# A change to a kernel

A Trainium2 kernel in raw Bass. Each change is traced through the code before it is run; then its result is given, and at the end why.

## The inputs

From the reference program:

~~~python
D_MODEL = 1024
BATCH = 1
SEQ = 512
DEPTH = 2
EPS = 1e-6
NEG_INF = -1e30
FORCED_SCORE = 1e9
NSA_HEADS = 8
NSA_KV_GROUPS = 2
NSA_HEAD_DIM = 64
CMP_BLOCK = 32
CMP_STRIDE = 16
CMP_HIDDEN = 256
SEL_BLOCK = 64
SEL_TOP_N = 16
WINDOW = 512
NSA_Q_BLOCK = 64
MLA_HEADS = 8
MLA_Q_RANK = 256
MLA_KV_RANK = 128
MLA_NOPE_DIM = 64
MLA_ROPE_DIM = 32
MLA_V_DIM = 64
ROPE_THETA = 10000.0
ATTN_Q_BLOCK = 128
REL_BUCKETS = 32
REL_MAX_DIST = 128
CONV_WIDTH = 3
D_FF = 2816
N_EXPERTS = 8
TOP_K = 2
D_FF_EXPERT = 1408
MOE_ROW_BLOCK = 256
NSA_Q_W = NSA_HEADS * NSA_HEAD_DIM
NSA_KV_W = NSA_KV_GROUPS * NSA_HEAD_DIM
NSA_GATE_W = NSA_HEADS * 3
EVEN_IN_SIZES = (NSA_Q_W,) + (NSA_KV_W,) * 6 + (NSA_GATE_W, MLA_Q_RANK, MLA_KV_RANK, MLA_ROPE_DIM)
EVEN_IN_W = sum(EVEN_IN_SIZES)
MIX_OUT_W = NSA_HEADS * NSA_HEAD_DIM + MLA_HEADS * MLA_V_DIM
DEPTH_2 = 1
CHUNK = 64
D_MIX = D_MODEL
LRU_WIDTH = D_MIX // 4
LRU_HEADS = 4
LRU_HEAD_DIM = LRU_WIDTH // LRU_HEADS
CONV_WIDTH_2 = 4
def setup_inputs(seed=0):
    out = dict(first_inputs(seed))
    for name, value in second_inputs(seed + 1).items():
        if name != "x":
            out[name + "_2"] = value
    return out
def setup_inputs(seed=0):
    import zlib
    import numpy as np
    out = dict(_drawn_inputs(seed))
    spreads = {}
    factors = {'nsa_q_norm': 6.854,
     'nsa_k_norm': 3.498,
     'mla_cq_norm': 3.376,
     'mla_ckv_norm': 3.224,
     'mla_q_norm': 4.216,
     'mla_k_norm': 4.639,
     'moe_b_router': 2.858,
     'norm1_g_2': 3.114,
     'lru_ba_2': 64.0,
     'lru_bx_2': 22.343,
     'lru_norm_g_2': 15.873,
     'fox_qnorm_g_2': 7.646,
     'fox_knorm_g_2': 7.891,
     'fox_norm_g_2': 14.781,
     'rwkv_w2_2': 8.0,
     'rwkv_a0_2': 5.802,
     'rwkv_kk_2': 145.45,
     'rwkv_ka_2': 6.065,
     'rwkv_ln_g_2': 33.444,
     'rwkv_ln_b_2': 35.089,
     'norm2_g_2': 3.843,
     'router_gb_2': 36.051,
     'router_eb_2': 37.465,
     'conv_b_2': 2.739}
    for name, (base, spread) in spreads.items():
        noise = np.random.default_rng([zlib.crc32(name.encode()), seed]).standard_normal(out[name].shape)
        drawn = base * np.exp(spread * noise) if base else spread * noise
        out[name] = jnp.asarray(drawn.astype(out[name].dtype))
    for name, factor in factors.items():
        out[name] = (out[name] * factor).astype(out[name].dtype)
    return out
~~~

## The kernel

This version passes the check below. Parts that the changes do not touch are left out, as marked.

~~~python
import math
from contextlib import ExitStack, contextmanager
import numpy as np
import concourse.bass as bass
from concourse import mybir
F32 = mybir.dt.float32
F32R = mybir.dt.float32r
ALU = mybir.AluOpType
ACT = mybir.ActivationFunctionType
AX = mybir.AxisListType
P = 128
SEQ, DM = 512, 1024
NT = SEQ // P
KD = DM // P
# ... lines 15 to 17 left out
def stage(nc, name, sems):
    handles = {s: nc.alloc_semaphore(f"{name}_{s}") for s in sems.split()}
    with nc.Block(name=name, no_gpsimd_drain=True) as block:
        yield block, handles
    nc.clear_and_free_semaphores(list(handles.values()))
    nc.all_engine_barrier(sem_only=True)
class Steps:
    def __init__(self, eng, sem):
        self.eng, self.sem, self.n = eng, sem, 0
    def __call__(self, ins):
        self.n += 1
        ins.then_inc(self.sem, 1)
# ... lines 30 to 43 stand in the diff
            @block.sync
            def _(sp):
# ... lines 46 to 53 stand in the diff
            for t in range(NT):
                nc.scalar.activation(xs[:, t], x[:, t], ACT.Copy, scale=ss[:, 3, t:t + 1]).then_inc(s["scaled"], 1)
            if ahead is not None:
# ... lines 57 to 67 stand in the diff
            if clear is not None:
                clear()
            if gain_loaded is not None:
                dve.wait_ge(*gain_loaded)
            for t in range(NT):
                dve.wait_ge(s["turned"], t + 1)
                for h in range(2):
                    g = bcast(gain[:, 4 * h:4 * h + 4].unsqueeze(2), [P, 4, P])
                    nc.vector.tensor_tensor(xnT[:, 4 * h:4 * h + 4, t * P:(t + 1) * P],
# ... lines 77 to 83 stand in the diff
                    ins = nc.tensor.transpose(PS[:, 2 * t + k // 4, (k % 4) * P:(k % 4 + 1) * P],
                                              xs[:, t].rearrange("p (m k) -> p k m", k=KD)[:, k], C.ident[:, :])
                ins.then_inc(s["turned"], 1)
# ... lines 87 to 99 stand in the diff
        @block.gpsimd
        def _(pool):
            constants(Steps(pool, s["made"]))
        def half(t, h):
# ... lines 104 to 112 stand in the diff
                act.wait_ge(s["turned"], t + 1)
                for h in ((0, 1) if t < 2 else (0,)):
                    ins = nc.scalar.activation(*half(t, h), ACT.Copy)
# ... lines 116 to 127 stand in the diff
            dve.wait_ge(s["rstd"], 1)
            dve.wait_ge(*loaded)
            for t in range(NT):
                nc.vector.scalar_tensor_tensor(out=xs[:, t], in0=x[:, t], scalar=ss[:, 3, t:t + 1], in1=gain,
                                               op0=ALU.mult, op1=ALU.mult).then_inc(s["scaled"], 1)
            for t in (2, 3):
                dve.wait_ge(s["turned"], t + 1)
                nc.vector.tensor_copy(*half(t, 1)).then_inc(s["placed_v"], 1)
            for a in range(2):
                dve.wait_ge(s["logit"], 2 * a + 2)
                nc.vector.tensor_copy(lg[:, 2 * a * P:(2 * a + 2) * P], PS[0:n, 6 + a, 0:2 * P]).then_inc(s["kept"], 1)
# ... lines 139 to 142 left out
        def _(pe):
# ... lines 144 to 151 left out
            def logits(t):
                pe.wait_ge(s["placed_a"], t + 1)
                if t >= 2:
                    pe.wait_ge(s["placed_v"], t - 1)
                for k in range(KD):
                    ins = nc.tensor.matmul(PS[0:n, 6 + t // 2, t % 2 * P:(t % 2 + 1) * P], w[:, k], xnT[:, k, t * P:(t + 1) * P], start=k == 0, stop=k == KD - 1)
                ins.then_inc(s["logit"], 1)
# ... lines 159 to 166 stand in the diff
                logits(t - 1)
            logits(NT - 1)
# ... lines 169 to 171 left out
def products(nc, C, name, jobs, ready=None, chained=False, loads=None):
    with stage(nc, name, "made taken steps") as (block, s):
        PS = C.PS
# ... lines 175 to 191 left out
            steps = Steps(dve, s["steps"])
# ... lines 193 to 199 left out
def norm_features(nc, C, name, groups, eps=EPS):
# ... lines 201 to 203 left out
    with ExitStack() as mem, stage(nc, name, "squared summed logged rstd steps normed") as (block, s):
        sq = mem.enter_context(nc.sbuf_tensor(name + "_sq", [P, 4, SEQ], F32))
        rs = mem.enter_context(nc.sbuf_tensor(name + "_rs", [P, 2 * B, SEQ], F32))
        tt = mem.enter_context(nc.sbuf_tensor(name + "_tt", [P, 2, SEQ], F32))
        ec = mem.enter_context(nc.sbuf_tensor(name + "_eps", [P, 1], F32))
        PS = C.PS
# ... lines 210 to 225 left out
                    nc.gpsimd.tensor_tensor(sq[rows, m % 4, 0:n], src, src, ALU.mult).then_inc(s["squared"], 1)
# ... lines 227 to 255 left out
            step = Steps(dve, s["steps"])
# ... lines 257 to 280 left out
def attention(nc, C, name, pairs, loads=None, beside=None):
# ... lines 282 to 289 left out
        PS = C.PS
# ... lines 291 to 387 left out
                nc.vector.tensor_tensor(at, at, bias[:, :, wb - w:wb], ALU.add).then_inc(s["biased"], 1)
# ... lines 389 to 423 left out
def split_product(nc, out, left, right, start, stop):
    (lh, ll), (rh, rl) = left, right
    nc.tensor.matmul(out, lh, rl, start=start, stop=False)
    nc.tensor.matmul(out, ll, rh, start=False, stop=False)
    return nc.tensor.matmul(out, lh, rh, start=False, stop=stop)
def low_alias(nc, name, shape):
    size = 4 * math.prod(shape[1:])
    return nc.alloc_sbuf_tensor_at(name, shape, F32R, offset=nc.sbuf_base - size)
def f32(ap):
    return ap.bitcast(F32)
def load_projection(sp, w, source, come, ks):
    for k in ks:
        sp.dma_start(w[k], source[:, k]).then_inc(come[k], 16)
def load_head_pairs(sp, w, source, come, ks):
    half = SEQ // HD // 2
    for k in ks:
# ... lines 440 to 447 stand in the diff
        outs = [(t, h) for t in range(NT) for h in range(2)]
# ... lines 449 to 473 stand in the diff
                dve.wait_ge(s["y_high"], k + 1)
                nc.vector.tensor_tensor(yL[:, k], yT[:, k], f32(yH[:, k]), ALU.subtract).then_inc(s["y_split"], 1)
                dve.wait_ge(s["w_high"], k + 1)
                nc.vector.tensor_tensor(wL[k], w[k], f32(wH[:, k]), ALU.subtract).then_inc(s["w_split"], 1)
# ... lines 478 to 484 stand in the diff
    with ExitStack() as mem, stage(nc, name, "made taken steps x_high x_split high split") as (block, s):
        if wH is None:
            wH = mem.enter_context(nc.sbuf_tensor(name + "_wH", [P, RH, KD, P], F32R))
        PS = C.PS
# ... lines 489 to 534 left out
            steps = Steps(dve, s["steps"])
# ... lines 536 to 558 left out
def gated_parts(nc, C, name, xnT, x, parts, F, wg, wu, wd):
# ... lines 560 to 567 left out
    with ExitStack() as mem:
        def sb(n, shape, dt=F32R):
            return mem.enter_context(nc.sbuf_tensor(name + n, shape, dt))
# ... lines 571 to 578 left out
        PS = C.PS
# ... lines 580 to 582 left out
        def first_pieces(sp):
            for c in range(UR):
                load_up(sp, 0, c)
        def first_high(act):
            for c in range(2):
# ... lines 588 to 594 stand in the diff
            def load_down(e, d):
# ... lines 596 to 608 left out
        def _(pe):
# ... lines 610 to 612 left out
            for e in range(parts):
# ... lines 614 to 624 left out
                for d in range(ND):
# ... lines 626 to 629 left out
                    for t in range(NT):
                        if c == 0:
                            pe.wait_ge(s["y_taken"], e * 8 + d // NF * NT + t + 1)
                        tok = slice(t * P, (t + 1) * P)
# ... lines 634 to 721 left out
class RouteTiles:
    def __init__(self, nc, mem, name, NC, NE, NW, OVER, V):
        def sb(n, shape, dt=F32):
            return mem.enter_context(nc.sbuf_tensor(name + n, shape, dt))
        self.nc, self.NE, self.CAP, self.OVER, self.NC, self.V = nc, NE, P + OVER, OVER, NC, V
# ... lines 727 to 731 left out
        self.x_come = nc.alloc_semaphore(name + "_x_come")
    def constants(self, mem, name, n):
        def sb(s, shape):
            return mem.enter_context(self.nc.sbuf_tensor(name + s, shape, F32))
        self.before, self.qi, self.slot, self.token = sb("_before", [P, P]), sb("_qi", [P, 16]), sb("_slot", [P, self.CAP]), mem.enter_context(self.nc.sbuf_tensor(name + "_token", [P, NT, 2], F32R))
# ... lines 737 to 755 left out
def plan_passes(nc, C, name, tiles, hits, token_rows, kept, pick, weigh, exps, busy, weights=None, token_weights=None, ring=None):
    Q, NC, NE, CAP, OVER, V = 16, len(hits), tiles.NE, tiles.CAP, tiles.OVER, tiles.V
    table, dests = tiles.table, tiles.dests
    def sb(n, shape, m):
        return m.enter_context(nc.sbuf_tensor(name + n, shape, F32))
# ... lines 761 to 769 left out
        PS = C.PS
# ... lines 771 to 816 left out
            step = Steps(dve, s["steps"])
# ... lines 818 to 918 left out
        self.loaded = [nc.alloc_semaphore(f"{name}_loaded{r}") for r in range(self.R)]
# ... lines 920 to 931 left out
        flat, come = self.w[:, i % self.R, 0:self.size(i)], self.loaded[i % self.R]
# ... lines 933 to 938 left out
        src = (self.wg if kind == "gate" else self.wu)(e, c)[:, n * self.HK:(n + 1) * self.HK]
# ... lines 940 to 948 left out
def sorted_passes(nc, C, name, x, xnT, ring, tiles, Q, NE, F, NW, OVER, V, least, weights, store_tile=None):
    table, dests, ids, x_come = tiles.table, tiles.dests, tiles.ids, tiles.x_come
    NF, HK, chunks, items = ring.NF, ring.HK, ring.chunks, ring.items
    R, AHEAD, CUT, size, w = ring.R, ring.AHEAD, ring.CUT, ring.size, ring.w
# ... lines 953 to 955 left out
    token_rows = C.token_rows[name]
# ... lines 957 to 964 left out
    after = lambda offset, last=NI - 1: {min(4 * c + offset, last): c for c in range(NC)}
# ... lines 966 to 979 left out
        def sb(n, shape, dt=F32R):
            return mem.enter_context(nc.sbuf_tensor(name + n, shape, dt))
        wH, wL = sb("_wH", [P, S, HK * 512]), sb("_wL", [P, S, HK * 512])
# ... lines 983 to 998 left out
        PS, used = C.PS, s["used"]
# ... lines 1000 to 1209 left out
                    nc.tensor.matmul(PS[:, 2 * t + half, :], M[:, t], OH[:, cols], start=False, stop=True).then_inc(s["summed"], 1)
# ... lines 1211 to 1306 left out
            step = Steps(dve, s["steps"])
# ... lines 1308 to 1325 left out
                    nc.vector.tensor_tensor(x[:, t], x[:, t], back[:, i % 4], ALU.add).then_inc(s["added"], 1)
# ... lines 1327 to 1406 left out
    C = Consts()
    C.PS = mem.enter_context(nc.psum_tensor("PS", [P, 8, 512], F32))
    C.ident = mem.enter_context(nc.sbuf_tensor("ident", [P, P], F32))
    C.ones = mem.enter_context(nc.sbuf_tensor("ones", [P, P], F32))
    C.ones64 = mem.enter_context(nc.sbuf_tensor("ones64", [P, P], F32))
    C.causal = mem.enter_context(nc.sbuf_tensor("causal", [P, P], F32))
    C.one = mem.enter_context(nc.sbuf_tensor("one", [P, 1], F32))
    C.root_of_one = mem.enter_context(nc.sbuf_tensor("root_of_one", [P, 1], F32))
    C.gains = mem.enter_context(nc.sbuf_tensor("gains", [P, 3, KD], F32))
    C.gains_come = nc.alloc_semaphore("gains_come")
# ... lines 1417 to 1500 left out
        def sb(name, shape, m=mem):
            return m.enter_context(nc.sbuf_tensor("ev_" + name, shape, F32))
        yT = sb("yT", [P, 8, SEQ])
        yL = low_alias(nc, "ev_yT_low", [P, 8, SEQ])
        front = sb("front", [P, 4, DM])
        frontL = low_alias(nc, "ev_front_low", [P, 4, DM])
# ... lines 1507 to 1509 left out
        come = [nc.alloc_semaphore(f"ev_wout{k}") for k in range(KD)]
# ... lines 1511 to 1517 left out
        ring = low_alias(nc, "ev_ring", [P, 2, KD, P])
        TcT = sb("TcT", [P, 2, SEQ])
        relb, none = sb("relb", [BUCKETS + 1, NH]), mem.enter_context(nc.sbuf_tensor("ev_none", [P, 32], U32))
        gx, gq, gk, gcq, gckv, gm = (sb(n, [P, w]) for n, w in (
            ("gx", KD), ("gq", 1), ("gk", 3), ("gcq", 2), ("gckv", 1), ("gm", 6)))
        loaded = {n: nc.alloc_semaphore("ev_loaded_" + n) for n in "gx small x0 x1 x2 x3 tables scratch bias zero w0 w1 w2 w3 w4 cmp mla rope".split()}
# ... lines 1524 to 1571 left out
                    ss = sb("ss", [P, 4, NT], m0)
# ... lines 1573 to 1622 left out
                        nc.vector.tensor_scalar(ss[:, 1], ss[:, 0], 1.0 / DM, EPS, ALU.mult, ALU.add).then_inc(s["mean"], 1)
# ... lines 1624 to 1642 left out
                            nc.tensor.matmul(PS[0:NH, 5 + i, :], relb[:, :], E[:, i * SEQ:(i + 1) * SEQ], start=True, stop=True)                                 .then_inc(s["made"], 1)
# ... lines 1644 to 1743 left out
        back = sb("wout", [P, 4, DM])
        backL = low_alias(nc, "ev_wout_low", [P, 4, DM])
# ... lines 1746 to 1754 left out
        sq = mem.enter_context(nc.sbuf_tensor("ev_hidden_sq", [P, len(srcs), SEQ], F32))
        rs = mem.enter_context(nc.sbuf_tensor("ev_hidden_rs", [FSUMS, SEQ], F32))
        tt = mem.enter_context(nc.sbuf_tensor("ev_hidden_tt", [FSUMS, SEQ], F32))
        both = mem.enter_context(nc.sbuf_tensor("ev_hidden_both", [P, SEQ], F32R))
        ec = mem.enter_context(nc.sbuf_tensor("ev_hidden_eps", [P, 1], F32))
        PS = C.PS
# ... lines 1761 to 1776 left out
            step = Steps(pool, s["made"])
# ... lines 1778 to 1844 left out
            step = Steps(dve, s["steps"])
# ... lines 1846 to 1871 left out
            nc.vector.tensor_tensor(both[low], rs[low], f32(both[low]), ALU.subtract).then_inc(s["rstd"], 1)
# ... lines 1873 to 1884 left out
        def sb(name, shape):
            return mem.enter_context(nc.sbuf_tensor("ev_cs_" + name, shape, F32))
        st, sc = sb("st", [P, 2, SEQ]), sb("sc", [P, 2, NT, 4, 32])
        sq, rs, tt, ec, m = sb("sq", [P, 64]), sb("rs", [P, 64]), sb("tt", [P, 64]), sb("ec", [P, 1]), sb("m", [P, 3, 32])
        PS = C.PS
# ... lines 1890 to 1904 left out
            nc.tensor.matmul(PS[:, 5, 0:64], C.ones64[:, :], sq[:, :], start=True, stop=True).then_inc(s["summed"], 1)
# ... lines 1906 to 1945 left out
            step = Steps(dve, s["steps"])
# ... lines 1947 to 1987 left out
        def sb(name, shape):
            return mem.enter_context(nc.sbuf_tensor("lh_" + name, shape, F32))
# ... lines 1990 to 2181 left out
def mixer_odd(nc, C, D, x, xnT):
    TAPS = 3
    with ExitStack() as mem:
        def sb(name, shape, m=mem):
            return m.enter_context(nc.sbuf_tensor("od_" + name, shape, F32))
# ... lines 2187 to 2189 left out
        front = sb("front", [P, 4, DM])
        frontL = low_alias(nc, "od_front_low", [P, 4, DM])
        come = [nc.alloc_semaphore(f"od_wout{k}") for k in range(KD)]
        wout = D["od_w_out"][0].rearrange("(k p) n -> p k n", p=P)
# ... lines 2194 to 2234 left out
        split_features(nc, C, "od_in", xnT, C.xL, xH, jobs, chained=True, loads=load_rest)
        memW.close()
# ... lines 2237 to 2243 stand in the diff
    step(nc.vector.tensor_reduce(top, scores, AX.X, ALU.max))
# ... lines 2245 to 2248 left out
def moe_top2(nc, C, D, x, xnT):
    NE, F = D["moe_w_gate"].shape[1], D["moe_w_gate"].shape[3]
    gv, uv = (D[n][0].rearrange("e (p k) f -> e p k f", k=KD) for n in ("moe_w_gate", "moe_w_up"))
    dv = D["moe_w_down"][0].rearrange("e (c p) d -> e p c d", p=P)
    cut = lambda v: lambda e, c: v[e][:, :, c * 512:min((c + 1) * 512, F)]
# ... lines 2254 to 2271 stand in the diff
                top_pair(nc, step, score[:, :, :], tiles, pair, one, two, rest, shape)
            def weigh(dve, step, s):
                nc.vector.tensor_tensor(pair[:, 3], pair[:, 2], pair[:, 0], ALU.subtract).then_inc(s["paired"], 1)
                dve.wait_ge(s["exped"], 1)
                step(nc.vector.tensor_scalar(pair[:, 1], pair[:, 4], 1.0, None, ALU.add))
                step(nc.vector.reciprocal(pair[:, 0], pair[:, 1]))
                step(nc.vector.tensor_tensor(pair[:, 2], pair[:, 4], pair[:, 0], ALU.mult))
# ... lines 2279 to 2289 stand in the diff
    F = D["ffn_w_gate"].shape[2] // parts
# ... lines 2291 to 2293 left out
def moe_groups(nc, C, D, x, xnT, store_tile):
    NE, F = D["exp_w_gate_2"].shape[1], D["exp_w_gate_2"].shape[3]
    NG = D["router_gw_2"].shape[2]
    PG = NE // NG
    gv, uv = (D[n][0].rearrange("(g h e) (p k) f -> g h p k e f", g=NG, h=2, k=KD) for n in ("exp_w_gate_2", "exp_w_up_2"))
    dv = D["exp_w_down_2"][0].rearrange("(g e) (c p) d -> g p (e c) d", g=NG, p=P)
# ... lines 2300 to 2316 stand in the diff
            chosen, w = sb("chosen", [P, NT, NG, PG], front), sb("w", [P, NT, PG], front)
            one, two, rest = (sb(n, [P, NT, PG], front) for n in ("one", "two", "rest"))
            pair = sb("pair", [P, 5, NT], front)
# ... lines 2320 to 2342 left out
            def exps(act, s):
                act.wait_ge(s["paired"], 1)
# ... lines 2345 to 2354 stand in the diff
CHUNK = 64
# ... lines 2356 to 2363 left out
def second_inputs(nc, C, D, xnT, xH, win, W, WL, wfl, loaded, pieces, small, smalls, cols, taps, wa, wx, xa, ga, fq, fq_even, fk, fk_even, fv, fl, pm, yT, decay):
    xL, PS = C.xL, C.PS
    RH, NF, NV = 3, 4, NT + 1
# ... lines 2367 to 2376 left out
    with ExitStack() as mem, stage(nc, "s_in", sems) as (block, s):
        def sb(n, shape, dt=F32):
            return mem.enter_context(nc.sbuf_tensor("s_in_" + n, shape, dt))
        wH = sb("wH", [P, RH, KD, P], F32R)
        xc, r, i_, la, h = (sb(n, [P, 2, SEQ]) for n in ("xc", "r", "i", "la", "h"))
        lc, lf, ones_row = sb("lc", [P, 6, 2]), sb("lf", [8, SEQ]), sb("one_row", [8, SEQ])
        sq, rs, tt, ec = sb("sq", [P, 4, SEQ]), sb("rs", [P, 4, SEQ]), xa[:, :, 0:SEQ], sb("eps", [P, 1])
# ... lines 2384 to 2388 left out
        def weights(j):
# ... lines 2390 to 2535 left out
        def _(dve):
# ... lines 2537 to 2653 left out
                if j == 17:
                    newton((8,), LW)
# ... lines 2656 to 2668 stand in the diff
            cols[n] = sb(n, [P, w])
        taps = sb("taps", [P, 4, 2])
# ... lines 2671 to 2679 left out
        come = [nc.alloc_semaphore(f"s_wout{k}") for k in range(KD)]
        wout = D["w_out_2"][0].rearrange("(k p) n -> p k n", p=P)
        wouts, woutsL = [fox[:, k] for k in range(KD)], [foxL[:, k] for k in range(KD)]
# ... lines 2683 to 2698 left out
        with ExitStack() as memW:
# ... lines 2700 to 2702 left out
            def clear():
# ... lines 2704 to 2707 left out
            def first_pieces(sp):
# ... lines 2709 to 2717 left out
        At, Bt, Kt, Rt, al, gl, bonus, rs, eLx, enL, eL = (
            memF.enter_context(nc.sbuf_tensor("rw_" + n, [P, 2, SEQ], F32)) for n in
            ("At", "Bt", "Kt", "Rt", "al", "gl", "bonus", "rs", "eLx", "enL", "eL"))
        masks, ocol, ec = sb("rw_masks", [P, 6, P], memF), sb("rw_ocol", [P, 2], memF), sb("rw_eps", [P, 1], memF)
        with ExitStack() as m:
# ... lines 2723 to 2727 left out
            for m in range(4):
                pairs.append(dict(q=[fq_even[:, m], fq[:, m]], k=[fk_even[:, m], fk[:, m]],
                                  v=lambda kb, n, m=m: fv[:, kb, (2 * m + n) * HD:(2 * m + n + 1) * HD], bias=causal, gate=None, first=None,
                                  start=True, stop=True, rows=[slice(n * HD, (n + 1) * HD) for n in range(2)], out=yT[:, 2 + m]))
# ... lines 2732 to 2738 stand in the diff
class ThirdBranch:
    sems = "shifted mixed kk first_low gates opened summed_low glc rooted cum past grown unit scaled_b affine keyed bonused bonus_sum bonus_done steps_d steps_a steps_p squared normsum nlog nroot"
    def __init__(self, nc, C, pm, cols, low, yT, At, Bt, Kt, Rt, al, gl, bonus, rs, eLx, enL, eL, restart, ocol, ec, shift, loaded):
# ... lines 2742 to 2896 left out
def rwkv(nc, C, D, yT, xnT, pm, cols, prep, spare, At, Bt, Kt, Rt, al, gl, bonus, eLx, enL, eL, masks):
    PR, HH = 2, 4
    with ExitStack() as mem:
        def sb(name, shape, m=mem):
            return m.enter_context(nc.sbuf_tensor("rw_" + name, shape, F32))
        p = pm[:, :, 1:]
        with ExitStack() as m:
# ... lines 2904 to 3029 left out
            with stage(nc, "rw_chunks", "made taken_v taken_a opened steps_v states_made states rows_made rows outs_made outs") as (block, s):
# ... lines 3031 to 3098 left out
                def _(dve):
# ... lines 3100 to 3109 left out
                    for c in range(7):
                        dve.wait_ge(s["states_made"], c + 1)
                        end = (c + 1) * CHUNK - 1
                        for hp in range(2):
                            nc.vector.tensor_tensor(S[half(hp), c + 1], PS[half(hp), slot[c % 2] + hp, 0:P].rearrange("p (b d) -> p b d", b=2),
                                                    bcast(eL[half(hp), :, end:end + 1], [HD, PR, HD]), ALU.mult).then_inc(s["states"], 1)
                        if c % 2 or c == 6:
                            t = c // 2
# ... lines 3118 to 3129 stand in the diff
        ec = sb("eps", [P, 2])
        PS = C.PS
# ... lines 3132 to 3137 stand in the diff
        @block.tensor
        def _(pe):
            def product(n, k):
                t, h = outs[n]
                tok, cols_ = slice(t * P, (t + 1) * P), slice(h * 512, (h + 1) * 512)
                return split_product(nc, PS[:, n, :], (yH[:, k, tok], yL[:, k, tok]), (wH[:, k, cols_], wL[k][:, cols_]), k == 0, k == KD - 1)
# ... lines 3144 to 3166 left out
        def _(act):
# ... lines 3168 to 3180 left out
            for i in range(2):
                act.wait_ge(s["summed"], i + 1)
                nc.scalar.activation(rs[:, i], PS[:, 6 + i, :], ACT.Ln, bias=ec[:, 0:1], scale=1.0 / HD).then_inc(s["logged"], 1)
            for i in range(2):
                act.wait_ge(s["logged"], i + 2)
# ... lines 3186 to 3191 stand in the diff
            def low(k):
                dve.wait_ge(s["y_high"], k + 1)
                nc.vector.tensor_tensor(yL[:, k], yT[:, k], f32(yH[:, k]), ALU.subtract).then_inc(s["y_split"], 1)
                dve.wait_ge(s["w_high"], k + 1)
# ... lines 3196 to 3225 left out
            for i in range(2):
                dve.wait_ge(s["biased"], i + 1)
                nc.vector.tensor_tensor(yT[:, 6 + i], centred[:, i], gl[:, i], ALU.mult).then_inc(s["gated"], 1)
            for k in (5, 6, 7):
                low(k)
# ... lines 3231 to 3237 stand in the diff
             "ones_row": lambda: np.ones((1, NH), np.float32), "wkv_masks": wkv_masks, "chunk_restart": chunk_restart}
def two_blocks(nc, D, out):
    stored = nc.alloc_semaphore("out_stored")
    with ExitStack() as mem:
        x = mem.enter_context(nc.sbuf_tensor("x", [P, NT, DM], F32))
        xnT = mem.enter_context(nc.sbuf_tensor("xnT", [P, KD, SEQ], F32))
# ... lines 3244 to 3249 stand in the diff
        C.slots = {n: dram(n + "_slots", [a, 1], U32) for n, a in most.items()}
        C.made_rows = {n: dram(n + "_made", [a, DM]) for n, a in most.items()}
        C.token_rows = {n: dram(n + "_tokens", [SEQ, DM]) for n in most}
# ... lines 3253 to 3263 stand in the diff
                sp.wait_ge(stored, 16 * NT)
# ... lines 3265 to 3277 left out
~~~

## The check

Each version is built for the chip and then run in the instruction-level simulator with its race detector on. The run must end, and the outputs must be finite and agree with the reference within bounds. A version can fail by a data race, a semaphore race, a deadlock, NaN or inf, wrong values, a read of memory that it has not written, or a refusal by the build. The simulator fills memory that was never written with NaN and refuses most reads of bytes that still belong to an earlier tile.

## Change 1, to the kernel above

~~~diff
--- before.py
+++ after.py
@@ -30,14 +30,14 @@
         self.eng.wait_ge(self.sem, self.n)
 def bcast(ap, shape):
     return ap.to_broadcast(shape)
-def keep_awake(nc, C):
-    for _ in range(24):
+def keep_awake(nc, C, n=24):
+    for _ in range(n):
         nc.tensor.transpose(C.PS[:, 7, 0:P], C.ident[:, :], C.ident[:, :])
 def stay_busy(nc, C, n, bank=7):
     for _ in range(n):
         nc.tensor.matmul(C.PS[:, bank, 0:P], C.ident[:, :], C.ones[:, :], start=True, stop=True)
-def norm_transpose(nc, C, x, gain, xnT, xs, name, loads=None, gain_loaded=None, clear=None, ahead=None):
-    with ExitStack() as mem, stage(nc, name, "squared_a squared_v mean root rstd scaled turned placed") as (block, s):
+def norm_transpose(nc, C, x, gain, xnT, xs, name, loads=None, gain_loaded=None, clear=None, ahead=None, squared=False):
+    with ExitStack() as mem, stage(nc, name, "squared_a squared_v summed mean root rstd scaled turned placed") as (block, s):
         ss = mem.enter_context(nc.sbuf_tensor(name + "_ss", [P, 4, NT], F32))
         PS = C.PS
         if loads is not None:
@@ -46,8 +46,9 @@
                 loads(sp)
         @block.scalar
         def _(act):
-            for t in (0, 1):
-                nc.scalar.activation(xs[:, t], x[:, t], ACT.Square, accum_out=ss[:, 0, t:t + 1]).then_inc(s["squared_a"], 1)
+            if not squared:
+                for t in (0, 1):
+                    nc.scalar.activation(xs[:, t], x[:, t], ACT.Square, accum_out=ss[:, 0, t:t + 1]).then_inc(s["squared_a"], 1)
             act.wait_ge(s["mean"], 1)
             nc.scalar.activation(ss[:, 2], ss[:, 1], ACT.Sqrt).then_inc(s["root"], 1)
             act.wait_ge(s["rstd"], 1)
@@ -57,11 +58,15 @@
                 ahead(act)
         @block.vector
         def _(dve):
-            for t in (2, 3):
-                nc.vector.tensor_tensor_reduce(out=xs[:, t], in0=x[:, t], in1=x[:, t], scale=1.0, scalar=0.0, op0=ALU.mult,
-                                               op1=ALU.add, accum_out=ss[:, 0, t:t + 1]).then_inc(s["squared_v"], 1)
-            dve.wait_ge(s["squared_a"], 2)
-            dve.wait_ge(s["squared_v"], 2)
+            if squared:
+                nc.vector.tensor_tensor(ss[:, 0], C.square_sums[:, 0], C.square_sums[:, 1], ALU.add).then_inc(s["summed"], 1)
+                dve.wait_ge(s["summed"], 1)
+            else:
+                for t in (2, 3):
+                    nc.vector.tensor_tensor_reduce(out=xs[:, t], in0=x[:, t], in1=x[:, t], scale=1.0, scalar=0.0, op0=ALU.mult,
+                                                   op1=ALU.add, accum_out=ss[:, 0, t:t + 1]).then_inc(s["squared_v"], 1)
+                dve.wait_ge(s["squared_a"], 2)
+                dve.wait_ge(s["squared_v"], 2)
             nc.vector.tensor_scalar(ss[:, 1], ss[:, 0], 1.0 / DM, EPS, ALU.mult, ALU.add).then_inc(s["mean"], 1)
             dve.wait_ge(s["root"], 1)
             nc.vector.reciprocal(ss[:, 3], ss[:, 2]).then_inc(s["rstd"], 1)
@@ -77,7 +82,7 @@
                                             PS[:, 2 * t + h].rearrange("p (k c) -> p k c", k=4), g, ALU.mult).then_inc(s["placed"], 1)
         @block.tensor
         def _(pe):
-            keep_awake(nc, C)
+            keep_awake(nc, C, 10 if squared else 24)
             for t in range(NT):
                 pe.wait_ge(s["scaled"], t + 1)
                 for k in range(KD):
@@ -87,13 +92,14 @@
             pe.wait_ge(s["placed"], 1)
             stay_busy(nc, C, 12, 0)
 def norm_route(nc, C, name, x, xs, xnT, gain, w, bias, score, n, loads, loaded, rows_kept, kept, constants):
-    with ExitStack() as mem, stage(nc, name, "squared_a squared_v mean root rstd scaled turned placed_a placed_v logit kept by_token made") as (block, s):
+    with ExitStack() as mem, stage(nc, name, "summed mean root rstd scaled turned placed_a placed_v logit kept by_token made") as (block, s):
         ss = mem.enter_context(nc.sbuf_tensor(name + "_ss", [P, 4, NT], F32))
         lg = mem.enter_context(nc.sbuf_tensor(name + "_lg", [n, SEQ], F32))
         PS = C.PS
         @block.sync
         def _(sp):
-            loads(sp)
+            if loads is not None:
+                loads(sp)
             for t in range(NT):
                 sp.wait_ge(s["scaled"], t + 1)
                 sp.dma_start(rows_kept[t * P:(t + 1) * P], xs[:, t]).then_inc(kept, 16)
@@ -104,9 +110,6 @@
             return xnT[:, 4 * h:4 * h + 4, t * P:(t + 1) * P], PS[:, 2 * (t % 3) + h].rearrange("p (k c) -> p k c", k=4)
         @block.scalar
         def _(act):
-            for t in (0, 1):
-                nc.scalar.activation(xnT[:, 2 * t:2 * t + 2].rearrange("p a b -> p (a b)"), x[:, t], ACT.Square,
-                                     accum_out=ss[:, 0, t:t + 1]).then_inc(s["squared_a"], 1)
             act.wait_ge(s["mean"], 1)
             nc.scalar.activation(ss[:, 2], ss[:, 1], ACT.Sqrt).then_inc(s["root"], 1)
             for t in range(NT):
@@ -116,12 +119,8 @@
                 ins.then_inc(s["placed_a"], 1)
         @block.vector
         def _(dve):
-            for t in (2, 3):
-                nc.vector.tensor_tensor_reduce(out=xnT[:, 2 * t:2 * t + 2].rearrange("p a b -> p (a b)"), in0=x[:, t], in1=x[:, t],
-                                               scale=1.0, scalar=0.0, op0=ALU.mult, op1=ALU.add,
-                                               accum_out=ss[:, 0, t:t + 1]).then_inc(s["squared_v"], 1)
-            dve.wait_ge(s["squared_a"], 2)
-            dve.wait_ge(s["squared_v"], 2)
+            nc.vector.tensor_tensor(ss[:, 0], C.square_sums[:, 0], C.square_sums[:, 1], ALU.add).then_inc(s["summed"], 1)
+            dve.wait_ge(s["summed"], 1)
             nc.vector.tensor_scalar(ss[:, 1], ss[:, 0], 1.0 / DM, EPS, ALU.mult, ALU.add).then_inc(s["mean"], 1)
             dve.wait_ge(s["root"], 1)
             nc.vector.reciprocal(ss[:, 3], ss[:, 2]).then_inc(s["rstd"], 1)
@@ -159,8 +158,7 @@
             def by_token(t):
                 pe.wait_ge(s["kept"], t // 2 + 1)
                 return nc.tensor.transpose(PS[:, 2, t * n:(t + 1) * n], lg[:, t * P:(t + 1) * P], C.ident[0:n, 0:n])
-            keep_awake(nc, C)
-            stay_busy(nc, C, 16)
+            keep_awake(nc, C, 10)
             turn(0)
             for t in range(1, NT):
                 turn(t)
@@ -440,8 +438,22 @@
         for n in range(2):
             head = k + n * half
             sp.dma_start(w[k][n * HD:(n + 1) * HD], source[head * HD:(head + 1) * HD]).then_inc(come[k], 16)
-def add_projection(nc, C, name, yT, yL, w, wL, x, source, come, early, paired=()):
-    with ExitStack() as mem, stage(nc, name, "y_high w_high y_split w_split made") as (block, s):
+def router_tensors(nc, C, mem, name, logits):
+    C.route_gain = mem.enter_context(nc.sbuf_tensor(name + "_gain", [P, DM], F32))
+    C.route_w = mem.enter_context(nc.sbuf_tensor(name + "_w_router", [P, KD, logits], F32))
+    C.route_b = mem.enter_context(nc.sbuf_tensor(name + "_b_router", [P, logits], F32))
+    return DM + (KD + 1) * logits
+def load_router(sp, C, gain, weights, come):
+    sp.dma_start(C.route_gain[:, :], gain.partition_broadcast(P).rearrange("p a n -> p (a n)")).then_inc(come, 16)
+    a = 0
+    for w, b in weights:
+        n = w.shape[2]
+        sp.dma_start(C.route_w[:, :, a:a + n], w[0].rearrange("(p k) n -> p k n", k=KD)).then_inc(come, 16)
+        sp.dma_start(C.route_b[:, a:a + n], b.partition_broadcast(P).rearrange("p a n -> p (a n)")).then_inc(come, 16)
+        a += n
+def add_projection(nc, C, name, yT, yL, w, wL, x, source, come, early, paired=(), ahead=None):
+    EARLY, LATE = range(KD - 2), range(KD - 2, KD)
+    with ExitStack() as mem, stage(nc, name, "y_high w_high y_split w_split made added") as (block, s):
         yH = mem.enter_context(nc.sbuf_tensor(name + "_yH", [P, KD, SEQ], F32R))
         wH = mem.enter_context(nc.sbuf_tensor(name + "_wH", [P, KD, DM], F32R))
         PS = C.PS
@@ -449,25 +461,38 @@
         @block.sync
         def _(sp):
             load_projection(sp, w, source, come, range(early, KD))
+            if ahead is not None:
+                ahead(sp)
         @block.scalar
         def _(act):
             for k in range(KD):
                 nc.scalar.activation(yH[:, k], yT[:, k], ACT.Copy).then_inc(s["y_high"], 1)
                 act.wait_ge(come[k], 32 if k in paired else 16)
                 nc.scalar.activation(wH[:, k], w[k], ACT.Copy).then_inc(s["w_high"], 1)
+            for n, (t, h) in enumerate(outs):
+                act.wait_ge(s["added"], n + 1)
+                nc.scalar.activation(PS[:, n, :], x[:, t, h * 512:(h + 1) * 512], ACT.Square, accum_out=C.square_sums[:, h, t:t + 1])
             nc.scalar.activation(C.root_of_one[:, :], C.one[:, :], ACT.Sqrt)
         @block.tensor
         def _(pe):
             stay_busy(nc, C, 12)
-            for k in range(KD):
+            def product(n, k):
+                t, h = outs[n]
+                tok, cols = slice(t * P, (t + 1) * P), slice(h * 512, (h + 1) * 512)
+                return split_product(nc, PS[:, n, :], (yH[:, k, tok], yL[:, k, tok]), (wH[:, k, cols], wL[k][:, cols]),
+                                     k == 0, k == KD - 1)
+            for k in EARLY:
                 pe.wait_ge(s["y_split"], k + 1)
                 pe.wait_ge(s["w_split"], k + 1)
-                for n, (t, h) in enumerate(outs):
-                    tok, cols = slice(t * P, (t + 1) * P), slice(h * 512, (h + 1) * 512)
-                    ins = split_product(nc, PS[:, n, :], (yH[:, k, tok], yL[:, k, tok]), (wH[:, k, cols], wL[k][:, cols]),
-                                        k == 0, k == KD - 1)
-                    if k == KD - 1:
-                        ins.then_inc(s["made"], 1)
+                for n in range(len(outs)):
+                    product(n, k)
+            for k in LATE:
+                pe.wait_ge(s["y_split"], k + 1)
+                pe.wait_ge(s["w_split"], k + 1)
+            for n in range(len(outs)):
+                for k in LATE:
+                    ins = product(n, k)
+                ins.then_inc(s["made"], 1)
         @block.vector
         def _(dve):
             for k in range(KD):
@@ -478,7 +503,7 @@
             for n, (t, h) in enumerate(outs):
                 dve.wait_ge(s["made"], n + 1)
                 dst = x[:, t, h * 512:(h + 1) * 512]
-                nc.vector.tensor_tensor(dst, PS[:, n, :], dst, ALU.add)
+                nc.vector.tensor_tensor(dst, PS[:, n, :], dst, ALU.add).then_inc(s["added"], 1)
 def split_features(nc, C, name, xnT, xL, xH, jobs, plain=(), chained=False, loads=None, wH=None):
     RH = 2
     NP = len(plain)
@@ -588,7 +613,7 @@
                 act.wait_ge(ups[c], 32)
                 nc.scalar.activation(upH[:, c], up[:, c], ACT.Copy)
         norm_transpose(nc, C, x, C.gains[:, 0], xnT, hT[:, 0:8].rearrange("p (t a) b -> p t (a b)", a=2), name + "_norm",
-                       first_pieces, (C.gains_come, 48), ahead=first_high)
+                       first_pieces, (C.gains_come, 48), ahead=first_high, squared=True)
         block, s = mem.enter_context(stage(nc, name, sems))
         @block.sync
         def _(sp):
@@ -2237,7 +2262,8 @@
         back = sb("wout", [P, 4, DM])
         backL = low_alias(nc, "od_wout_low", [P, 4, DM])
         add_projection(nc, C, "od_out", yT, yL, [t[:, k] for t in (front, back) for k in range(4)],
-                       [t[:, k] for t in (frontL, backL) for k in range(4)], x, wout, come, 4)
+                       [t[:, k] for t in (frontL, backL) for k in range(4)], x, wout, come, 4,
+                       ahead=lambda sp: load_router(sp, C, D["od_ffn_norm"], [(D["moe_w_router"], D["moe_b_router"])], C.moe_loaded))
         nc.clear_and_free_semaphores(list(loaded.values()) + come)
         nc.all_engine_barrier(sem_only=True)
 def first_max(nc, step, scores, index, low, top, at, hit, shape):
@@ -2254,18 +2280,13 @@
     with ExitStack() as mem:
         def sb(name, shape, m=mem):
             return m.enter_context(nc.sbuf_tensor("moe_" + name, shape, F32))
-        loaded, kept = nc.alloc_semaphore("moe_loaded"), nc.alloc_semaphore("moe_kept")
+        kept = nc.alloc_semaphore("moe_kept")
         ring = ExpertWeights(nc, mem, "moe_pass", F, cut(gv), cut(uv), lambda e: dv[e], 0)
         tiles = RouteTiles(nc, mem, "moe_plan", 2, NE, 0, 32, 5)
         one, two, pair = sb("one", [P, NT, NE]), sb("two", [P, NT, NE]), sb("pair", [P, 5, NT])
         with ExitStack() as front:
-            wr, br, score = sb("wr", [P, KD, NE], front), sb("br", [P, NE], front), sb("score", [P, NT, NE], front)
-            xs, gx = sb("xs", [P, NT, DM], front), sb("gx", [P, DM], front)
-            def loads(sp):
-                for dst, src in ((gx[:, :], D["od_ffn_norm"].partition_broadcast(P).rearrange("p a n -> p (a n)")),
-                                 (wr[:, :, :], D["moe_w_router"][0].rearrange("(p k) n -> p k n", k=KD)),
-                                 (br[:, :], D["moe_b_router"].partition_broadcast(P).rearrange("p a n -> p (a n)"))):
-                    sp.dma_start(dst, src).then_inc(loaded, 16)
+            score = sb("score", [P, NT, NE], front)
+            xs = sb("xs", [P, NT, DM], front)
             rest, shape = sb("rest", [P, NT, NE], front), [P, NT, NE]
             constants = tiles.constants(front, "moe_plan", NE)
             def pick(step):
@@ -2279,11 +2300,11 @@
             def exps(act, s):
                 act.wait_ge(s["paired"], 1)
                 nc.scalar.activation(pair[:, 4], pair[:, 3], ACT.Exp).then_inc(s["exped"], 1)
-            norm_route(nc, C, "moe_norm", x, xs, xnT, gx[:, :], wr, br[:, :], score, NE, loads, (loaded, 48), C.token_rows["moe_pass"], kept, constants)
+            norm_route(nc, C, "moe_norm", x, xs, xnT, C.route_gain[:, :], C.route_w[:, :, 0:NE], C.route_b[:, 0:NE], score, NE, None, (C.moe_loaded, 48), C.token_rows["moe_pass"], kept, constants)
             Q = plan_passes(nc, C, "moe_plan", tiles, [one, two], C.token_rows["moe_pass"], kept, pick, weigh, exps, (10, 16, 16), ring=ring)
         w1, w2 = pair[:, 0], pair[:, 2]
         sorted_passes(nc, C, "moe_pass", x, xnT, ring, tiles, Q, NE, F, 0, 32, 5, 8, (w1, w2))
-        nc.clear_and_free_semaphores([loaded, kept, tiles.x_come, *ring.loaded])
+        nc.clear_and_free_semaphores([kept, tiles.x_come, *ring.loaded])
         nc.all_engine_barrier(sem_only=True)
 def ffn(nc, C, D, x, xnT):
     parts = 2
@@ -2300,17 +2321,13 @@
     with ExitStack() as mem:
         def sb(name, shape, m=mem):
             return m.enter_context(nc.sbuf_tensor("hm_" + name, shape, F32))
-        loaded, kept = nc.alloc_semaphore("hm_loaded"), nc.alloc_semaphore("hm_kept")
+        kept = nc.alloc_semaphore("hm_kept")
         ring = ExpertWeights(nc, mem, "hm_pass", PG * F, lambda e, c: gv[e, c], lambda e, c: uv[e, c], lambda e: dv[e], PG)
         tiles = RouteTiles(nc, mem, "hm_plan", 1, NG, PG, 0, 0)
         with ExitStack() as front:
-            wr, br, score = sb("wr", [P, KD, NG + NE], front), sb("br", [P, NG + NE], front), sb("score", [P, NT, NG + NE], front)
-            xs, gx = sb("xs", [P, NT, DM], front), sb("gx", [P, DM], front)
+            score = sb("score", [P, NT, NG + NE], front)
+            xs = sb("xs", [P, NT, DM], front)
             def loads(sp):
-                sp.dma_start(gx[:, :], D["norm2_g_2"].partition_broadcast(P).rearrange("p a n -> p (a n)")).then_inc(loaded, 16)
-                for w, b, a, n in (("router_gw_2", "router_gb_2", 0, NG), ("router_ew_2", "router_eb_2", NG, NE)):
-                    sp.dma_start(wr[:, :, a:a + n], D[w][0].rearrange("(p k) n -> p k n", k=KD)).then_inc(loaded, 16)
-                    sp.dma_start(br[:, a:a + n], D[b].partition_broadcast(P).rearrange("p a n -> p (a n)")).then_inc(loaded, 16)
                 ring.first(sp, 0)
             constants = tiles.constants(front, "hm_plan", NG)
             group, ex, sel, t = sb("group", [P, NT, NG], front), sb("ex", [P, NT, NG], front), sb("sel", [P, NT, PG], front), sb("t", [P, 4, NT], front)
@@ -2345,10 +2362,10 @@
                 nc.scalar.activation(ex[:, :, :], ex[:, :, :], ACT.Exp).then_inc(s["exped"], 1)
                 act.wait_ge(s["paired"], 2)
                 nc.scalar.activation(pair[:, 4], pair[:, 3], ACT.Exp).then_inc(s["exped"], 1)
-            norm_route(nc, C, "hm_norm", x, xs, xnT, gx[:, :], wr, br[:, :], score, NG + NE, loads, (loaded, 80), C.token_rows["hm_pass"], kept, constants)
+            norm_route(nc, C, "hm_norm", x, xs, xnT, C.route_gain[:, :], C.route_w[:, :, 0:NG + NE], C.route_b[:, 0:NG + NE], score, NG + NE, loads, (C.hm_loaded, 80), C.token_rows["hm_pass"], kept, constants)
             Q = plan_passes(nc, C, "hm_plan", tiles, [group], C.token_rows["hm_pass"], kept, pick, weigh, exps, (5, 4, 20), w[:, :, :], C.token_weights)
         sorted_passes(nc, C, "hm_pass", x, xnT, ring, tiles, Q, NG, PG * F, PG, 0, 0, NG, None, store_tile)
-        nc.clear_and_free_semaphores([loaded, kept, tiles.x_come, *ring.loaded])
+        nc.clear_and_free_semaphores([kept, tiles.x_come, *ring.loaded])
         nc.all_engine_barrier(sem_only=True)
 LW, FW, RW = 256, 512, 256
 XA0, GA0, FQ0, FK0, FV0, FL0, PC0, IN_W = 0, 256, 512, 1024, 1536, 2048, 2056, 2952
@@ -2656,13 +2673,14 @@
             for half in range(2):
                 nc.vector.scalar_tensor_tensor(out=yT[:, half], in0=ga[:, half], scalar=cols["lng"][:, half:half + 1], in1=rs[:, 0],
                                                op0=ALU.mult, op1=ALU.mult)
-def mixer_second(nc, C, D, x, xnT):
+def mixer_second(nc, C, D, x, xnT, router_size):
     with ExitStack() as mem:
         def sb(name, shape, m=mem):
             return m.enter_context(nc.sbuf_tensor("s_" + name, shape, F32))
+        pm = sb("pm", [P, 7, SEQ + 1])
+        assert router_size <= 7 * (SEQ + 1)
         yT = sb("yT", [P, 8, SEQ])
         yL = low_alias(nc, "s_yT_low", [P, 8, SEQ])
-        pm = sb("pm", [P, 7, SEQ + 1])
         cols = {}
         for n, w in (("lng", 2), ("cb", 2), ("ba", 2), ("bx", 2), ("lam", 2), ("fqg", 1), ("fkg", 1), ("fng", 4),
                      ("mu", 7), ("w0", 2), ("a0", 2), ("kk", 2), ("ka", 2), ("rk", 2), ("rlg", 2), ("rlb", 2), ("fb", 1)):
@@ -2732,7 +2750,8 @@
             attention(nc, C, "s_fox", pairs, lambda sp, s: prep.sync(sp, s, masks, D), prep)
         spare = [t.rearrange("p t (h c) -> p t h c", h=4) for t in (fq, fk, fk_even, fv)]
         rwkv(nc, C, D, yT, xnT, pm, cols, prep, spare, At, Bt, Kt, Rt, al, gl, bonus, eLx, enL, eL, masks)
-        end_and_project(nc, C, yT, yL, wouts, woutsL, x, wout, come, At, Bt, Kt, Rt, eL, bonus, gl, cols)
+        end_and_project(nc, C, yT, yL, wouts, woutsL, x, wout, come, At, Bt, Kt, Rt, eL, bonus, gl, cols,
+                        lambda sp: load_router(sp, C, D["norm2_g_2"], [(D["router_gw_2"], D["router_gb_2"]), (D["router_ew_2"], D["router_eb_2"])], C.hm_loaded))
         memF.close()
         nc.clear_and_free_semaphores(list(loaded.values()) + come)
         nc.all_engine_barrier(sem_only=True)
@@ -3118,12 +3137,12 @@
                             dve.wait_ge(s["rows_made"], t + 1)
                             nc.vector.tensor_tensor(rows4(SA, t), bank_view(PS[:, slot[2]:slot[2] + 2, :], HD), rows4(AZ, t)[:, :, :, HD:P],
                                                     ALU.add).then_inc(s["rows"], 1)
-def end_and_project(nc, C, yT, yL, w, wL, x, source, come, o, centred, sq, rs, tt, bonus, gl, cols):
+def end_and_project(nc, C, yT, yL, w, wL, x, source, come, o, centred, sq, rs, tt, bonus, gl, cols, ahead):
     GN = 64e-5
     LATE = (6, 7)
     EARLY = range(6)
     outs = [(t, h) for t in range(NT) for h in range(2)]
-    with ExitStack() as mem, stage(nc, "s_out", "meant centred squared summed logged rstd steps normed biased gated y_high w_high y_split w_split made") as (block, s):
+    with ExitStack() as mem, stage(nc, "s_out", "meant centred squared summed logged rstd steps normed biased gated y_high w_high y_split w_split made added") as (block, s):
         def sb(n, shape, dt=F32):
             return mem.enter_context(nc.sbuf_tensor("s_out_" + n, shape, dt))
         yH, wH = sb("yH", [P, KD, SEQ], F32R), sb("wH", [P, KD, DM], F32R)
@@ -3132,6 +3151,7 @@
         @block.sync
         def _(sp):
             load_projection(sp, w, source, come, range(KD))
+            ahead(sp)
         @block.gpsimd
         def _(pool):
             nc.gpsimd.memset(ec[:, :], GN).then_inc(s["logged"], 1)
@@ -3186,6 +3206,9 @@
                 nc.scalar.activation(rs[:, i], rs[:, i], ACT.Exp, scale=-0.5).then_inc(s["rstd"], 1)
             for k in range(3, KD):
                 high(k)
+            for n, (t, h) in enumerate(outs):
+                act.wait_ge(s["added"], n + 1)
+                nc.scalar.activation(PS[:, n, :], x[:, t, h * 512:(h + 1) * 512], ACT.Square, accum_out=C.square_sums[:, h, t:t + 1])
             nc.scalar.activation(C.root_of_one[:, :], C.one[:, :], ACT.Sqrt)
         @block.vector
         def _(dve):
@@ -3231,7 +3254,7 @@
             for n, (t, h) in enumerate(outs):
                 dve.wait_ge(s["made"], n + 1)
                 dst = x[:, t, h * 512:(h + 1) * 512]
-                nc.vector.tensor_tensor(dst, PS[:, n, :], dst, ALU.add)
+                nc.vector.tensor_tensor(dst, PS[:, n, :], dst, ALU.add).then_inc(s["added"], 1)
 CONSTANTS = {"bucket_table": bucket_table, "rope_table": rope_tables, "rope_spread": rope_spread,
              "head_pick": sums_twice, "head_spread": spread_twice,
              "norm_sums": norm_sums, "norm_spread": norm_spread,
@@ -3244,6 +3267,7 @@
         xL = low_alias(nc, "xnT_low", [P, KD, SEQ])
         C = make_consts(nc, mem)
         C.xL = xL
+        C.square_sums = xnT[:, 0, 0:2 * NT].rearrange("p (h t) -> p h t", h=2)
         def dram(name, shape, dt=F32):
             return nc.dram_tensor(name, shape, dt, kind="Internal").ap()
         most = {"moe_pass": 15 * 160 + 32, "hm_pass": 8 * P}
@@ -3253,11 +3277,19 @@
         C.token_weights = dram("hm_pass_token_weights", [SEQ, 4])
         mixer_even(nc, C, D, x, xnT)
         ffn(nc, C, D, x, xnT)
-        mixer_odd(nc, C, D, x, xnT)
-        moe_top2(nc, C, D, x, xnT)
-        mixer_second(nc, C, D, x, xnT)
-        moe_groups(nc, C, D, x, xnT, lambda sp, t: sp.dma_start(out[0, t * P:(t + 1) * P], x[:, t]).then_inc(stored, 16))
-        nc.clear_and_free_semaphores([C.gains_come])
+        C.moe_loaded, C.hm_loaded = nc.alloc_semaphore("moe_router_loaded"), nc.alloc_semaphore("hm_router_loaded")
+        with ExitStack() as router:
+            router_tensors(nc, C, router, "moe", D["moe_w_router"].shape[2])
+            mixer_odd(nc, C, D, x, xnT)
+            moe_top2(nc, C, D, x, xnT)
+        logits = D["router_gw_2"].shape[2] + D["router_ew_2"].shape[2]
+        with ExitStack() as router:
+            size = router_tensors(nc, C, router, "hm_early", logits)
+        mixer_second(nc, C, D, x, xnT, size)
+        with ExitStack() as router:
+            router_tensors(nc, C, router, "hm", logits)
+            moe_groups(nc, C, D, x, xnT, lambda sp, t: sp.dma_start(out[0, t * P:(t + 1) * P], x[:, t]).then_inc(stored, 16))
+        nc.clear_and_free_semaphores([C.gains_come, C.moe_loaded, C.hm_loaded])
         with nc.Block(name="store", no_gpsimd_drain=True) as block:
             @block.sync
             def _(sp):
~~~

### Trace

1. The hunks in order.
- `keep_awake` takes a count (bank 7). `norm_transpose` gains `squared` and a semaphore `summed`.
- `norm_transpose`, scalar and vector: the squares are skipped when `squared`, and DVE adds two rows of `C.square_sums` into `ss[:, 0]`. PE issues 10 or 24 transposes.
- `norm_route`: squares and both `squared_*` semaphores go, `summed` comes, `loads` may be None, and `stay_busy` is dropped.
- `router_tensors` and `load_router` are new (gain, weights, bias; one semaphore).
- `add_projection`: `ahead`, semaphore `added`, late k 6 and 7 run bank by bank, and ACT squares x into banks 0 to 7 with `accum_out`.
- `gated_parts` passes `squared=True`. `mixer_odd` loads the MoE router early.
- `moe_top2` and `moe_groups` use `C.route_*` and outer semaphores (48 and 80).
- `mixer_second`: `pm` is allocated first, with an assert on size.
- `end_and_project`: `ahead`, `added`, squares on ACT.
- `two_blocks`: `C.square_sums` lies in `xnT[:, 0, 0:8]`; router tensors get three scopes.

2. Shapes of the sums. `xnT[:, 0, 0:8]` becomes [P, 2, 4]. ACT writes `C.square_sums[:, h, t:t + 1]`, a [P, 1] column. n=0 is (t0,h0), n=1 is (t0,h1), n=7 is (t3,h1), so eight distinct columns are filled. DVE adds two [P, 4] rows into `ss[:, 0]`, also [P, 4]. Each column covers 512 features and the two halves make 1024, matching `1.0 / DM`. The removed code likewise wrote `accum_out` into columns that nothing had initialised, so this output replaces its destination. Arithmetic agrees.

3. Can the ACT square collide in PSUM? In `add_projection` the last late product of bank n raises `made`. DVE waits `made >= n+1`, reads bank n and raises `added`. ACT waits `added >= n+1`, then writes bank n. At n=0 PE may be in bank 1 and DVE waits for bank 1. At n=3 ACT is in bank 3, DVE in 4 or later and PE further on. At n=7 PE has finished. PE never returns to a bank, since both late k are inside the n loop. ACT may write PSUM with a 4-byte dtype, which fp32 is. The chain made, added closes it.

4. Does reordering k break accumulation? Bank n gets k=0..5 in the early loop, with `start` at k=0 only, then k=6 and 7 with `stop` at 7. One group per bank is open at a time, so no `first_mm` clears another's bits (the Trainium skill's PSUM page makes this per bank and quadrant). `stay_busy(nc, C, 12)` touches bank 7 before any product, and the k=0 product restarts it. PE waits `y_split` and `w_split` up to 8, and DVE raises each 8 times before it waits for `made`; no cycle arises there.

5. Could ACT and DVE deadlock on `added`? ACT issues all `y_high` and `w_high` before its first `added` wait. DVE needs those and `made`; PE needs the splits. Nothing needed by DVE or PE comes after the ACT wait. In `end_and_project` the ACT loop stands after `for k in range(3, KD): high(k)`, the last of its conversions, and `added` is in the stage's list and raised by the last DVE loop. Its product loop is partly left out; the banks and `outs` are the same.

6. Is the x half read by ACT complete? `.then_inc(s["added"], 1)` is attached to the DVE add itself, so it fires on completion. Later DVE adds touch other halves.

7. Who overwrites the sums in `xnT` between writer and reader? Writers run in the output stages, whose operands include yT, yL, the w tiles, x and fresh yH, wH; neither xnT nor xL is passed. The last accumulator write has no semaphore, yet the stage's end separates it from the next stage: the x adds crossed that same boundary without one, and `all_engine_barrier` follows. The reader is the first DVE instruction of the norm. xnT is written there only after `turned`, which follows `scaled`, `rstd`, `root`, `mean` and `summed`. The old `norm_route` scribbled squares into xnT, and those lines are gone. Ordered.

8. Waits removed with the square blocks: `squared_a >= 2` and `squared_v >= 2` protected `ss[:, 0]`. The replacement waits `summed >= 1` before `tensor_scalar` reads it, which closes the same-engine read-after-write. In `norm_transpose` `summed` stays zero when unused.

9. Router loads. MoE: gain, w, b give 3 × 16 = 48, the waited value. Second: gain plus two pairs give 5 × 16 = 80. Each semaphore is allocated once, has no other increments, and is cleared after `moe_groups`. `dve.wait_ge(*loaded)` precedes the use of gain; a wait for the weights on PE, if any, is in left-out lines, whose argument pair is unchanged in meaning.

10. Does the early second load hit live memory? `hm_early` takes 1024 + 9·logits floats, then its scope closes, and `pm`, 7 × 513 = 3591 floats, starts at the same base. The assert bounds it. The load is issued in `s_out`, after rwkv's stages have ended; `end_and_project` receives no `pm`. The tensors under names `hm_*` are allocated later with the same shapes, order and base, so the addresses match. The bytes were written by the DMA, and the write is complete at `hm_loaded >= 80`. Other allocations in `moe_groups` come above them. Does yL still alias yT? `low_alias` follows `sb("yT")` immediately, so yes.

11. Names: SBUF `moe_w_router` could equal an input's name. The passing code has SBUF `x` besides the input x, so that sharing is already tolerated if inputs are named by key. `C.route_w[:, :, 0:NE]` indexed as `w[:, k]` gives [P, NE].

12. Space: the MoE router adds 4096 + 9·8·4 = 4384 bytes to `mixer_odd` and to the sorted passes. The total cannot be formed from the printed lines. In `mixer_second` nothing grows.

13. Weighing: no fault found. The riskiest access is the early DMA into `pm`'s bytes, closed by the stage barriers before `s_out`, the assert and the wait for 80. What remains is SBUF room in the MoE part and unseen users of pm or xnT. The forecast is a pass.

Verdict before the run: it passes the check (chance of passing: 80 in 100).

### Result

The version read memory that it had not written, or went out of bounds.

~~~text
RuntimeError: Attempt to read data for sbuf tensor hm_gain (id: 266) accessed memory that's potentially conflicting with
  - hm_early_gain (line 442, 
~~~

## Trying a fix

The message refuses a read through `hm_gain` (id 266), because its bytes conflict with `hm_early_gain`. Line 442 is printed with the latter: the `C.route_gain` allocation in `router_tensors`. The rest is cut. In `s_out`, `load_router` runs while `C.route_gain` is still the `hm_early` tensor, so the DMA writes those bytes in that name. Then `router_tensors(nc, C, router, "hm", logits)` rebinds it to a new tensor at the same address, which `norm_route` reads and nobody wrote. That line set it off; `C.route_w` and `C.route_b` have the same slip. A repair that keeps the early load must read through the tensors that were loaded and keep their space reserved. Holding `hm_early` open would stop `pm` sharing the space; restoring the handles does not. The `moe` tensors keep one allocation and need no mending.

~~~diff
--- before.py
+++ after.py
@@ -3288,5 +3288,7 @@
         mixer_second(nc, C, D, x, xnT, size)
         with ExitStack() as router:
+            early = C.route_gain, C.route_w, C.route_b
             router_tensors(nc, C, router, "hm", logits)
+            C.route_gain, C.route_w, C.route_b = early
             moe_groups(nc, C, D, x, xnT, lambda sp, t: sp.dma_start(out[0, t * P:(t + 1) * P], x[:, t]).then_inc(stored, 16))
         nc.clear_and_free_semaphores([C.gains_come, C.moe_loaded, C.hm_loaded])
~~~

Gain, weights and bias are now read through the tensors that the DMA wrote, after the wait for 80. The `hm` tensors only reserve the same range, so allocations in `moe_groups` stay above it and no space is added. The handles were already used after their scope closed, as the DMA's destination. What remains is a refusal of such a read, or a later fault in the second MoE hidden so far. A pass is likely. Chance of passing: 87 in 100.

The patched version passed the check.

The run confirms that reads through the restored handles pass the check; the patched version was not run on a chip. Addresses, transfers and waits are unchanged, so the patch only quiets the ownership check, and it gives up nothing of the change. The forecast has weights and bias read "after the wait for 80"; printed is only `dve.wait_ge(*loaded)`, ahead of the gain, so for the other two it guesses at left-out lines.

## Why change 1 failed

The rule is the checker's: bytes belong to the tensor through which they were last written, and most reads through another tensor at the same address are refused. The check states the refusal of bytes that still belong to an earlier tile. That the last write decides the owner is read off the message, which names `hm_early_gain`, and off the passing run. Before the change `gx`, `wr` and `br` in `moe_groups` were each loaded and read through one handle.

On a chip the failing version would likely read the right data: base, shapes and order are equal, `pm` is finished when the load is issued, and `hm_loaded` at 80 covers five DMAs, which the Trainium skill's DMA page says means all data landed. No chip run shows it.

The trace in hindsight. Step 10 went wrong. It says "The bytes were written by the DMA, and the write is complete at `hm_loaded >= 80`." That settles address and time, and assumes that a write through one tensor counts as a write of another at the same place, against the check's own text. The two calls of `router_tensors`, and the single `load_router` for `C.hm_loaded` that runs between them, are all printed, so the missing writer could be seen before the run.

Step 13 named the early DMA into these bytes as the riskiest access, and closed it with barriers, the size assert and the wait, none of which bears on ownership. The recounts hold: 48, 80, 7 × 513 = 3591 and 4384 bytes. The patched version leaves them as they were.

To carry over. Where several tensors hold the same bytes in turn, as after a load is moved ahead of a scope, check that each read goes through the tensor, or a view of it, through which the bytes were last written, because this checker tracks ownership as well as address and order.
